# A change to a kernel

A Trainium2 kernel in raw Bass. Each change is traced through the code before it is run; then its result is given, and at the end why.

## The inputs

From the reference program:

~~~python
D_MODEL = 1024
BATCH = 1
SEQ = 512
DEPTH = 1
DEC_BATCH = 8
DEC_SEQ = 16
PAST_LEN = 1024
CHUNK = 64
GM_CHUNK = 128
GM_HEADS = 8
GM_HEAD_DIM = 128
GM_WIDTH = GM_HEADS * GM_HEAD_DIM
SSD_HEADS = 16
SSD_HEAD_DIM = 64
SSD_WIDTH = SSD_HEADS * SSD_HEAD_DIM
SSD_GROUPS = 2
SSD_STATE = 128
CONV_W = 4
CONV_DIM = SSD_WIDTH + 2 * SSD_GROUPS * SSD_STATE
D_MIX = GM_WIDTH + SSD_WIDTH
D_IN_PROJ = 2 * GM_WIDTH + SSD_WIDTH + CONV_DIM + SSD_HEADS
D_FF = 2816
N_MOD = 9
EPS = 1e-6
kernel_name = "hymba_gmlp_ssd_macaron_adaln_stream"
_drawn_inputs = setup_inputs
def setup_inputs(seed: int = 0) -> dict:
    key = jax.random.key(seed)
    ks = jax.random.split(key, 25)
    f32 = jnp.float32
    def nrm(k, shape, s):
        return jax.random.normal(k, shape, f32) * s
    dt0 = jnp.exp(jax.random.uniform(ks[17], (DEPTH, SSD_HEADS), f32, math.log(1e-3), math.log(1e-1)))
    return {
        "x_prompt": nrm(ks[0], (BATCH, SEQ, D_MODEL), 1.0),
        "x_sample": nrm(ks[1], (DEC_BATCH, DEC_SEQ, D_MODEL), 1.0),
        "state_ssm": nrm(ks[2], (DEPTH, DEC_BATCH, SSD_HEADS, SSD_HEAD_DIM, SSD_STATE), 0.1),
        "state_conv": nrm(ks[3], (DEPTH, DEC_BATCH, CONV_W - 1, CONV_DIM), 0.5),
        "c_prompt": nrm(ks[4], (BATCH, D_MODEL), 1.0),
        "c_sample": nrm(ks[5], (DEC_BATCH, D_MODEL), 1.0),
        "w_ada": nrm(ks[6], (DEPTH, D_MODEL, N_MOD * D_MODEL), 0.5 * D_MODEL ** -0.5),
        "b_ada": nrm(ks[7], (DEPTH, N_MOD * D_MODEL), 0.02),
        "norm_g": 1.0 + nrm(ks[8], (DEPTH, 3, D_MODEL), 0.02),
        "ffn_w1": nrm(ks[9], (DEPTH, 2, D_MODEL, 2 * D_FF), D_MODEL ** -0.5),
        "ffn_w2": nrm(ks[10], (DEPTH, 2, D_FF, D_MODEL), D_FF ** -0.5),
        "w_in": nrm(ks[11], (DEPTH, D_MODEL, D_IN_PROJ), D_MODEL ** -0.5),
        "gm_norm_g": 1.0 + nrm(ks[12], (DEPTH, GM_WIDTH), 0.02),
        "gm_ws": nrm(ks[13], (DEPTH, GM_HEADS, GM_CHUNK, GM_CHUNK), GM_CHUNK ** -0.5),
        "gm_b": 1.0 + nrm(ks[14], (DEPTH, GM_HEADS, GM_CHUNK), 0.02),
        "conv_w": nrm(ks[15], (DEPTH, CONV_W, CONV_DIM), CONV_W ** -0.5),
        "conv_b": nrm(ks[16], (DEPTH, CONV_DIM), 0.02),
        "dt_bias": dt0 + jnp.log(-jnp.expm1(-dt0)),
        "a_log": jnp.log(jax.random.uniform(ks[18], (DEPTH, SSD_HEADS), f32, 1.0, 16.0)),
        "d_skip": 1.0 + nrm(ks[19], (DEPTH, SSD_HEADS), 0.1),
        "ssd_norm_g": 1.0 + nrm(ks[20], (DEPTH, SSD_WIDTH), 0.02),
        "w_out": nrm(ks[21], (DEPTH, D_MIX, D_MODEL), D_MIX ** -0.5),
        "final_norm_g": 1.0 + nrm(ks[22], (D_MODEL,), 0.02),
        "w_ada_final": nrm(ks[23], (D_MODEL, 2 * D_MODEL), 0.5 * D_MODEL ** -0.5),
        "b_ada_final": nrm(ks[24], (2 * D_MODEL,), 0.02),
    }
def setup_inputs(seed=0):
    import zlib
    import numpy as np
    out = dict(_drawn_inputs(seed))
    spreads = {}
    factors = {'gm_norm_g': 8.398,
     'gm_b': 46.035,
     'd_skip': 5.295,
     'ssd_norm_g': 32.939,
     'final_norm_g': 2.875,
     'b_ada_final': 2.833}
    for name, (base, spread) in spreads.items():
        noise = np.random.default_rng([zlib.crc32(name.encode()), seed]).standard_normal(out[name].shape)
        drawn = base * np.exp(spread * noise) if base else spread * noise
        out[name] = __import__('jax').numpy.asarray(drawn.astype(out[name].dtype))
    for name, factor in factors.items():
        out[name] = (out[name] * factor).astype(out[name].dtype)
    return out
~~~

## The kernel

This version passes the check below. Parts that the changes do not touch are left out, as marked.

~~~python
from contextlib import ExitStack
import concourse.bass as bass
from concourse import mybir
F32 = mybir.dt.float32
F32R = mybir.dt.float32r
ACT = mybir.ActivationFunctionType
ALU = mybir.AluOpType
AX = mybir.AxisListType
P = 128
D_MODEL = 1024
SEQ = 512
DEC_BATCH = 8
DEC_SEQ = 16
TOK = SEQ + DEC_BATCH * DEC_SEQ
HALF = TOK // 2
BANK = 512
# ... lines 17 to 22 left out
FF_TILES = D_FF // P
PARTS = (4, 4, 4, 4, 3, 3)
PART0 = (0, 4, 8, 12, 16, 19)
PLAIN = 2
KQ = KD // 2
WB = KQ * P
SLOTS = 7
# ... lines 30 to 72 left out
def trunk_program(nc, x_prompt, x_sample, state_ssm, state_conv, c_prompt, c_sample, w_ada, b_ada, norm_g,
# ... lines 74 to 100 left out
    after = sb("after", [P, 2, P])
# ... lines 102 to 105 left out
    sq = sb("sq", [P, TOK])
# ... lines 107 to 130 left out
    slots += [sb(f"slot{i}", [P, 2 * WB], F32R, reg) for i in range(4, SLOTS - 1)]
# ... lines 132 to 143 left out
    slots.append(sb(f"slot{SLOTS - 1}", [P, 2 * WB], F32R, reg))
# ... lines 145 to 227 left out
    blk_hi, blk_lo, blk_done, s_sum = sem("blk_hi"), sem("blk_lo"), sem("blk_done"), sem("s_sum")
    snap, c_sum, silu_done, hidp_done, down_used = (
        sem("snap"), sem("c_sum"), sem("silu_done"), sem("hidp_done"), sem("down_used"))
# ... lines 231 to 315 left out
    snaps = {"s0": sq[:, 0:HALF], "p7": sq[:, HALF:TOK], "s1": rT[:, 0:HALF], "s2": rT[:, HALF:TOK]}
    c11, c21, c22 = silg[:, 0:HALF], hidp[:, 0:HALF], hidp[:, HALF:TOK]
    w_bank, z_bank = acc[0][:, 0:HALF], acc[0][:, BANK:BANK + HALF]
    x_bank = [pC[:, i * BANK:i * BANK + HALF] for i in range(2)]
# ... lines 320 to 359 left out
    N_PAIR = FF_TILES
    PART_OF = [part for part, kh in enumerate(PARTS) for _ in range(kh)]
    BLK_PAIR, BLK_DOWN, JOB_PAIR, JOB_DOWN, JOB_END = [], [], [], [], []
    for part, kh in enumerate(PARTS):
        for _ in range(kh):
            BLK_PAIR.append(JOB_END[-1] if JOB_END else 0)
            JOB_PAIR.append(len(JOB_END))
            JOB_END.append(BLK_PAIR[-1] + (4 if len(BLK_PAIR) <= PLAIN else SLOTS))
# ... lines 368 to 370 left out
    NB, JOBS = JOB_END[-1], len(JOB_END)
# ... lines 372 to 374 left out
    for p, b in enumerate(BLK_PAIR):
        for j in range(4 if p < PLAIN else SLOTS):
            BLOCK[b + j] = ("plain" if p < PLAIN else "wino", p, FIRST_ROLES[j] if p == PLAIN else j)
# ... lines 378 to 380 left out
    DUO_ROWS = ({1: 0, 2: 1, 5: 2, 7: 3, 9: 4, 11: 5, 13: 6, 15: 7, 16: 8, 18: 9, 19: 10, 21: 11}, {3: 16, 7: 17})
# ... lines 382 to 393 left out
    def slot_of(fi, b, lo, cols):
        return slots[SLOT_OF[fi][b % SLOTS]][:, lo * WB:lo * WB + cols]
# ... lines 396 to 412 left out
    def wino_before(fi, p):
        return fi * (N_PAIR - PLAIN) + p - PLAIN
# ... lines 415 to 417 left out
    def down_halves(fi, part, d):
        if d == 2 and third_beside(fi, part):
            p = PART0[part] + PARTS[part] - 1
            return x_bank[(p + 1) % 2], x_bank[p % 2]
# ... lines 422 to 472 left out
    def _(sp):
        def first_col(col):
            return col if isinstance(col, int) else sp.snap(col)
# ... lines 476 to 482 left out
        def load_duo(duo, js=range(2)):
            m = ADA_FIRST + 2 * duo
            src, c = (wada, m) if m < ADA_MAIN else (wadaf, m - ADA_MAIN)
            if duo == DUO_GAP[0] + 1:
                sp.wait_ge(blk_done, BLK_DOWN[-1])
            elif not lane_of(duo):
# ... lines 489 to 492 left out
        def load_job(fi, r):
            w = raw[raw_of(fi, r)]
            done = raw_in[raw_of(fi, r)]
            if r >= 2:
                sp.wait_ge(blk_lo, fi * NB + JOB_END[r - 2])
# ... lines 498 to 521 left out
        def load_first(s):
# ... lines 523 to 526 left out
            elif s >= 3:
# ... lines 528 to 550 left out
        load_ffn(0, 2, {JOB_PAIR[g] + 2 + int(g < N_PAIR - 1 and PART_OF[g + 1] != PART_OF[g]): duo + 1
                        for g, duo in DUO_ROWS[0].items()})
# ... lines 553 to 555 left out
        sp.wait_ge(blk_lo, NB)
# ... lines 557 to 610 left out
    def _(pool):
# ... lines 612 to 637 left out
        def norm_samples(m, used0, shift, scale):
# ... lines 639 to 648 left out
            for j in range(KD):
# ... lines 650 to 659 left out
                if m == 0:
                    pool.wait_ge(mod_ready, j // 2 + 1)
                    st.done(nc.gpsimd.tensor_tensor(out=tv, in0=tv, in1=per_stream[0], op=ALU.mult))
                    nc.gpsimd.tensor_tensor(out=tv, in0=tv, in1=per_stream[1], op=ALU.add).then_inc(tms_ready, 1)
# ... lines 664 to 666 left out
                if m == 3 and j:
                    pool.wait_ge(prod_ready, 2 * KD + j + 1)
                    st.done(nc.gpsimd.tensor_tensor(out=tv, in0=tv, in1=per_stream[0], op=ALU.mult))
                    nc.gpsimd.tensor_tensor(out=tv, in0=tv, in1=per_stream[1], op=ALU.add).then_inc(tms_ready, 1)
# ... lines 671 to 681 left out
                nc.gpsimd.tensor_tensor(out=to, in0=tv, in1=per_stream[1], op=ALU.add).then_inc(tms_ready, 1)
        norm_samples(0, None, 0, KD)
        pool.wait_ge(blk_done, BLK_DOWN[-1])
# ... lines 685 to 720 left out
    def _(pe):
# ... lines 722 to 769 left out
        def mean_square(m):
# ... lines 771 to 781 left out
            if j is not None:
                for c in range(TT):
                    if c == 0:
                        pe.wait_ge(sqhalf_ready, j + 1)
                    elif c == HALF // P:
# ... lines 787 to 825 left out
        def duo_rows(duo):
# ... lines 827 to 830 left out
            elif not lane_of(duo):
# ... lines 832 to 870 left out
        def plain_first(fi):
            g = fi * NB
            order = [j // 2 + KQ * (j % 2) for j in range(KD)] if fi else FIRST_TILE
            rows, cols = (FIRST_ROWS, FIRST_COLS) if fi == 0 else ({}, {})
            for j, k in enumerate(order):
# ... lines 876 to 881 left out
                    keep_clock(4)
                pe.wait_ge(nhi_ready, 2 * fi * KD + j + 1)
                for d, lo, a in ((0, 0, hn_hi), (0, 1, hn_hi), (1, 0, hn_hi), (0, 0, hn_lo), (1, 0, hn_lo), (1, 1, hn_hi)):
                    b = 2 * odd + d
                    if a is hn_lo and d == 0:
                        pe.wait_ge(hn_ready, 2 * fi * KD + j + 1)
                    if a is hn_hi and kk == 0:
                        pe.wait_ge(blk_lo if lo else blk_hi, g + b + 1)
                    ends = (d, lo, a) in ((0, 0, hn_lo), (1, 1, hn_hi))
                    w = slot_of(fi, b, lo, WB)[:, kk * P:(kk + 1) * P]
                    for h in range(2):
                        last = mm(half(acc[d], h), w, a[:, k * TOK + h * HALF:k * TOK + (h + 1) * HALF],
                                  start=(j == 0 and a is hn_hi and lo == 0), stop=(j == KD - 1 and ends))
                        if j == KD - 1 and ends:
                            last.then_inc(blk_done, 1)
        def plain_pair(fi, p):
            b = BLK_PAIR[p]
            for d in range(2):
                for odd in range(2):
                    j = 2 * d + odd
                    pe.wait_ge(blk_lo, fi * NB + b + j + 1)
                    if odd == 0:
                        pe.wait_ge(silu_done if d == 0 else hidp_done, fi * N_PAIR + p)
                    whi_, wlo_ = (slot_of(fi, b + j, lo, WB) for lo in range(2))
                    for kk in range(KQ):
                        k = odd * KQ + kk
                        for t, (w, a) in enumerate(((whi_, hn_hi), (whi_, hn_lo), (wlo_, hn_hi))):
                            for h in range(2):
                                last = mm(half(acc[d], h), w[:, kk * P:(kk + 1) * P],
                                          a[:, k * TOK + h * HALF:k * TOK + (h + 1) * HALF],
                                          start=(k == 0 and t == 0), stop=(k == KD - 1 and t == 2))
                    last.then_inc(blk_done, 1)
        def product(fi, b, out, block, first, groups=None):
            pe.wait_ge(blk_lo, fi * NB + b + 1)
            whi_, wlo_ = (slot_of(fi, b, lo, WB) for lo in range(2))
            for kk in range(KQ):
                if groups is not None:
                    pe.wait_ge(t_ready, groups + kk + 1)
                a_hi, a_lo = block(kk)
                for t, (w, a) in enumerate(((whi_, a_hi), (whi_, a_lo), (wlo_, a_hi))):
                    last = mm(out, w[:, kk * P:(kk + 1) * P], a, start=(first and kk == 0 and t == 0),
                              stop=(kk == KQ - 1 and t == 2), skip_group_check=not first)
            last.then_inc(blk_done, 1)
        def wino_pair(fi, p, cols):
            b, n, x = BLK_PAIR[p], wino_before(fi, p), x_bank[p % 2]
            pe.wait_ge(silu_done, fi * N_PAIR + p - 1)
            product(fi, b, x, b11, True)
            if cols is not None and p > PLAIN:
                duo_cols(cols)
            if p == PLAIN:
                pe.wait_ge(silu_done, fi * N_PAIR + p)
                product(fi, b + 1, w_bank, b21, True)
                if cols is not None:
                    duo_cols(cols)
                pe.wait_ge(snap, 4 * n + 1)
                product(fi, b + 2, x, t2, False, 6 * fi)
                product(fi, b + 3, z_bank, t3, True)
                pe.wait_ge(snap, 4 * n + 2)
                pe.wait_ge(t_ready, 6 * fi + KQ + 2)
                product(fi, b + 4, x, t1, False)
                pe.wait_ge(snap, 4 * n + 3)
                product(fi, b + 5, z_bank, t4, False)
                pe.wait_ge(snap, 4 * n + 4)
                product(fi, b + 6, x, b22, False)
                return
# ... lines 947 to 953 stand in the diff
            pe.wait_ge(snap, 4 * n + 2)
            product(fi, b + 3, z_bank, t4, False)
            pe.wait_ge(snap, 4 * n + 3)
            product(fi, b + 4, x, t1, False)
            product(fi, b + 5, w_bank, b21, True)
            pe.wait_ge(snap, 4 * n + 4)
            product(fi, b + 6, x, b22, False)
        def first_downs(fi, part):
            b, kt, third = fi * NB + BLK_DOWN[part], PARTS[part], third_beside(fi, part)
            other = kt - 1 if kt == KQ - 1 else kt - 2
            pe.wait_ge(hid_ready, fi * N_PAIR + PART0[part] + kt - 1)
            for stretch in range(2):
                for d in range(3 if third else 2):
                    end = other if d else kt - 1
                    ks = range(end, kt) if stretch else range(end)
                    a = down_halves(fi, part, d)
                    beside = range(1 if third and d == 2 and not stretch else 2)
                    w = [slot_as(fi, BLK_DOWN[part] + d, lo) for lo in range(2)]
                    if 0 in ks:
                        pe.wait_ge(blk_lo, b + d + 1)
                        if d == 0:
                            wait(pe, down_used, (fi * len(PARTS) + part) * KD)
                        elif d == 1:
                            pe.wait_ge(c_sum, 3 * (wino_before(fi, PART0[part] + kt - 1) + 1))
                    elif d == 0:
                        pe.wait_ge(hid_ready, fi * N_PAIR + PART0[part] + kt)
                    left = [(k, t, h) for k in ks for t in range(3) for h in beside]
                    if third and d == 2 and stretch:
                        left += [(k, t, 1) for k in range(end) for t in range(3)]
                        left.sort(key=lambda x: (x[2], x[0]))
                    for k, t, h in left:
                        last = mm(a[h], w[t // 2][:, k, :],
                                  (hid_hi, hid_lo)[t % 2][:, k * TOK + h * HALF:k * TOK + (h + 1) * HALF],
                                  start=(k == 0 and t == 0), stop=(k == kt - 1 and t == 2))
                    if kt - 1 in ks:
                        last.then_inc(blk_done, 1)
        TURNS = {3: {12: 0}, 4: {12: 1}, 5: {6: 2}, 6: {0: 3, 12: 4}, 7: {9: 5}}
        def z_tile(f):
            pe.wait_ge(prod_ready, 3 * KD + f + 1)
            pe.wait_ge(tms_ready, 3 * KD + f + 2)
            if f == KD - 1:
                pe.wait_ge(rms_sqrt, 5)
            else:
                wait(pe, z_rowed, f)
            for c in range(TT):
                last = nc.tensor.transpose(z_bank_of(f)[:, c * P:(c + 1) * P], tmp[f % 2][:, c * P:(c + 1) * P],
                                           ident[:, :])
            last.then_inc(z_tr, 1)
        def shift_row(kind, fs=range(KD)):
            pe.wait_ge(down_used, 2 * len(PARTS) * KD - 1 + kind)
            for f in fs:
                v = sh_wide[:, f * P:(f + 1) * P] if kind else modc[:, 9 * KD + f, 0:1].broadcast_to([P, P])
                last = nc.tensor.transpose(shift_rows[kind][:, f * P:(f + 1) * P], v, ident[:, :])
            last.then_inc(r_tr, 1)
        def down(fi, part, d):
            b, kt, a = BLK_DOWN[part] + d, PARTS[part], down_halves(fi, part, d)
            before = (fi * len(PARTS) + part) * KD
            pe.wait_ge(blk_lo, fi * NB + b + 1)
            if d == 1:
                pe.wait_ge(c_sum, 3 * (wino_before(fi, PART0[part] + kt - 1) + 1))
            else:
                wait(pe, down_used, before + max(d - 1 - int(third_beside(fi, part) and d < 5), 0))
            halves_first = part == len(PARTS) - 1 and d == KD - 1
            w = [slot_as(fi, b, lo) for lo in range(2)]
            ks = [(k, t, h) for k in range(kt) for t in range(3) for h in range(2)]
# ... lines 1019 to 1023 left out
            for j, (k, t, h) in enumerate(ks):
                if j in turned:
                    z_tile(turned[j])
                if d == 0 and t == 0 and h == 0 and k in (0, kt - 1):
                    pe.wait_ge(hid_ready, fi * N_PAIR + PART0[part] + (kt if k else kt - 1))
# ... lines 1029 to 1033 left out
            last.then_inc(blk_done, 1)
        def ffn(fi):
            cols = None
            for part, kh in enumerate(PARTS):
                for p in range(PART0[part], PART0[part] + kh):
                    if p == 0:
                        plain_first(fi)
                    elif p < PLAIN:
# ... lines 1042 to 1046 left out
                    cols = DUO_ROWS[fi].get(p)
# ... lines 1048 to 1165 left out
        for s in range(LAST_P):
# ... lines 1167 to 1169 left out
            def inner(k, s=s):
# ... lines 1171 to 1175 left out
                elif k == YO_AT and s + 1 == LAST_P:
# ... lines 1177 to 1277 left out
        def ws_two(k):
            if k < Y_LAG:
                y_tile(KD - Y_LAG + k)
            elif k < Y_LAG + KD // 2:
# ... lines 1282 to 1322 left out
    def _(act):
        st = Steps(act, act_step)
        A = nc.scalar.activation
        def hi(n, i=0):
# ... lines 1327 to 1330 left out
            if isinstance(i, int) and n < 2:
                act.wait_ge(blk_done, NB - 3 + n)
# ... lines 1333 to 1337 left out
        def blk(fi, b):
            if b >= NB:
                return
            kind, p, j = BLOCK[b]
            if kind == "wino" and j in S_AT:
                act.wait_ge(s_sum, 4 * wino_before(fi, p) + (FIRST_S_AT if p == PLAIN else S_AT)[j])
            elif fi == 0 and kind == "plain" and p == 0:
                act.wait_ge(first_in[j // 2], 32)
            else:
                act.wait_ge(raw_in[raw_of(fi, job_of(b))], raw_count(fi, job_of(b)))
            if b >= SLOTS:
                act.wait_ge(blk_done, fi * NB + b - SLOTS + 1)
            elif fi:
                act.wait_ge(unit_done, U_OY if b < 3 else U_END)
            A(slot_as(fi, b, 0), source_of(fi, b), ACT.Copy).then_inc(blk_hi, 1)
# ... lines 1353 to 1432 left out
                    shifted(1, order, j + 1, shift)
                high(1, order, j)
            prod0[0] += KD
            tms0[0] += KD
        act.wait_ge(c_in, 32)
        A(c_sil[:, :], c_row[:, :], ACT.Silu).then_inc(c_silu, 1)
        act.dma_start(b_row[0:N_MOD * KD, :], b_ada[0].rearrange("(r c) -> r c", c=P)).then_inc(setup_in, 16)
        act.dma_start(b_row[N_MOD * KD:MODT, :], b_ada_final.rearrange("(r c) -> r c", c=P)).then_inc(setup_in, 16)
        for r, src in ((R_NORM, norm_g[0].rearrange("a (r c) -> (a r) c", c=P)),
                       (R_FINAL, final_norm_g.rearrange("(r c) -> r c", c=P)),
                       (R_SSDN, ssd_norm_g[0].rearrange("(r c) -> r c", c=P)),
                       (R_CW, conv_w[0].rearrange("a (r c) -> (a r) c", c=P)),
                       (R_CB, conv_b[0].rearrange("(r c) -> r c", c=P))):
            act.dma_start(p_row[r:r + src.shape[0], :], src).then_inc(setup_in, 16)
        def copy_c():
            act.wait_ge(masks_done, 1)
            act.wait_ge(c_tr, 1)
            c_cols = pB[:, 0:KD * NSTR].rearrange("p (k c) -> p k c", c=NSTR)
            A(c_f32[:, :, 0:NSTR], c_cols, ACT.Copy).then_inc(c_used, 1)
        for c in range(TT):
            act.wait_ge(x_in[c], 16)
            A(hn_lo[:, 0:D_MODEL], x_row[c][:, :], ACT.Square, accum_out=rcol[:, c:c + 1]).then_inc(tok_sq, 1)
            act.wait_ge(tok_sq, c + 1)
            if c == 1:
                copy_c()
        act.wait_ge(masks_done, 1)
        A(rcol[:, :], rcol[:, :], ACT.Sqrt, bias=eps_t[:, 0:1], scale=1.0 / D_MODEL).then_inc(rms_sqrt, 1)
        copy_r(0)
        def duo_row(duo):
            lane = lane_of(duo)
            act.wait_ge(d_mm, duo + 1 + int(duo in DUO_GAP))
            if not lane:
                wait(act, d_tr, duo)
            A(srow[:, lane * ADA_COLS:(lane + 1) * ADA_COLS], q_rows[lane], ACT.Copy).then_inc(d_row, 1)
        def t_high(fi, kk):
            act.wait_ge(t_sum, 3 * (KQ * fi + kk + 1))
            A(t_part(0, kk, 0, 1), t2_f(kk), ACT.Copy)
            A(t_part(0, kk, 1, 3), t34_f(kk)[:, :], ACT.Copy).then_inc(thi_ready, 1)
        def t1_high(fi):
            act.wait_ge(blk_done, fi * NB + BLK_PAIR[PLAIN])
            for q in range(2):
                A(hn_hi[:, 2 * q * TOK:2 * (q + 1) * TOK].rearrange("p (k x) -> p k x", k=2)[:, :, HALF:TOK],
                  t1_two(q), ACT.Copy).then_inc(thi_ready, 1)
        def hid_high(fi, p):
            act.wait_ge(hidp_done, fi * N_PAIR + p + 1)
            A(tile(hid_hi, p - PART0[PART_OF[p]]), hidp[:, :], ACT.Copy).then_inc(hhi_ready, 1)
        def plain_pair(fi, p):
            b = BLK_PAIR[p]
            act.wait_ge(blk_done, fi * NB + b + 2)
            A(split2(silg[:, :]), halves(acc[0]), ACT.Silu).then_inc(silu_done, 1)
            if p == 0:
                t_high(fi, 0)
                blk(fi, b + 7)
                t_high(fi, 1)
                hid_high(fi, p)
                blk(fi, b + 8)
                return
            t_high(fi, 2)
            blk(fi, b + 5)
            t_high(fi, 3)
            blk(fi, b + 6)
            t1_high(fi)
        def wino_pair(fi, p):
            b, n = BLK_PAIR[p], wino_before(fi, p)
            x = x_bank[p % 2]
# ... lines 1498 to 1504 stand in the diff
                snapshot("s1", x, 3)
                blk(fi, b + 5)
                blk(fi, b + 6)
                snapshot("p7", z_bank, 4)
                hid_high(fi, p - 1)
                blk(fi, b + 7)
                snapshot("s2", x, 5)
# ... lines 1512 to 1517 stand in the diff
                blk(fi, b + 8)
                snapshot("s1", x, 3)
                blk(fi, b + 9)
                blk(fi, b + 10)
# ... lines 1522 to 1533 stand in the diff
                for p in range(PART0[part], PART0[part] + kh):
                    if p < PLAIN:
# ... lines 1536 to 1542 stand in the diff
                    st.done(A(vecs[:, 1, :], vecs[:, 1, :], ACT.Exp))
                if part == last_part:
                    sqrt_table()
                for d in range(KD):
                    blk(fi, BLK_DOWN[part] + d + 7)
                    if part < last_part:
                        continue
                    if fi == 0 and d in (5, 6):
                        hi(d - 5)
                    if fi == 1 and d > 2:
                        for n in {3: (0,), 4: (1, 2), 5: (3,), 6: (4,), 7: (5,)}[d]:
                            z_row(n)
                    wait(act, sq_added, squares + d - fi)
                    if d == KD - 1:
                        last_square((1, 4)[fi], x0[0] + d + 1)
                        continue
                    act.wait_ge(x_ready, x0[0] + d + 1)
                    A((rT if fi == 1 and d % 2 == 0 else sq)[:, :], tile(xT, d), ACT.Square).then_inc(sq_ready, 1)
                    if fi == 1:
                        if d == 0:
                            act.wait_ge(mod_ready, 6)
                        z_prompt(d)
            x0[0] += KD
        x0 = [0]
        norm_first()
        for b in range(4, SLOTS):
            blk(0, b)
        ffn(0, 0)
        rms_root(1)
        copy_r(1)
        act.wait_ge(mod_ready, 5)
        norm(1, 0, 3 * KD)
        for q in range(2):
            duo_row(DUO_GAP[0] + q)
        hi(U_X + 2)
        act.wait_ge(st_tr, 3)
        A(stT[:, :, :], pB[:, BANK:BANK + CT * 24].rearrange("p (j r) -> p j r", r=24), ACT.Copy).then_inc(st_done, 1)
        done(U_X)
        A(split2(sq[0:2 * QUAD, :]), halves(pC)[0:2 * QUAD], ACT.Copy).then_inc(dt_rowed, 1)
        def softplus():
            act.wait_ge(dt_z_ready, 1)
            st.done(A(dt_e[:, :], dt_z[:, :], ACT.Abs))
            st.done(A(dt_e[:, :], dt_e[:, :], ACT.Exp, scale=-1.0))
            A(dt_e[:, :], dt_e[:, :], ACT.Ln, bias=1.0).then_inc(dt_e_ready, 1)
        def xbc_in(n, i, j):
            p = n % 2
            b = j % 2
            done(n, i)
            wait(act, conv_done, i * 2 + (j - 1))
            A(xpad[b][:, 3:3 + HALF], acc[p][:, 0:HALF], ACT.Copy)
            A(xpad[b][:, 3 + HALF:PAD_P], acc[p][:, BANK:BANK + SEQ - HALF], ACT.Copy)
            A(by_stream(xpad[b][:, PAD_P:PAD], PAD_S)[:, :, 3:PAD_S],
              by_stream(acc[p][:, BANK + SEQ - HALF:BANK + HALF]), ACT.Copy).then_inc(acc_free[p], 1)
        def xbc_out(n, i, j):
            b = j % 2
            act.wait_ge(conv_done, i * 2 + (j + 1))
            if j < XT_:
                dst = tmp[b]
                wait(act, conv_tr, i * 2 + (j - 1))
            else:
                dst = bcf[:, j - XT_, :]
            A(dst[:, 0:SEQ], cacc[:, 0:SEQ], ACT.Silu)
            A(by_stream(dst[:, SEQ:TOK]), by_stream(cacc[:, PAD_P:PAD], PAD_S)[:, :, 0:DEC_SEQ],
              ACT.Silu).then_inc(xcv_ready, 1)
        def conv_out(i, j):
            act.wait_ge(conv_tr, i * 2 + (j + 1))
# ... lines 1609 to 1766 left out
        for q in range(2):
            duo_row(DUO_GAP[1] + q)
        for b in range(4, SLOTS):
# ... lines 1770 to 1775 left out
    def _(dve):
        V = nc.vector
# ... lines 1778 to 1787 left out
        def add_gated(n, i, f, q, count_x):
# ... lines 1789 to 1795 left out
            ins = V.tensor_tensor(out=x, in0=x, in1=gated[:, :], op=ALU.add)
# ... lines 1797 to 1800 left out
        def gated_prompt(x, a, q, f, s, e):
            p = s % HALF
            return V.scalar_tensor_tensor(out=x[:, s:e], in0=a[s // HALF][:, p:p + e - s], scalar=gate[:, q, f * GRP:f * GRP + 1],
                                          in1=x[:, s:e], op0=ALU.mult, op1=ALU.add)
# ... lines 1805 to 1808 left out
        def add_samples(x):
            return V.tensor_tensor(out=x[:, SEQ:TOK], in0=x[:, SEQ:TOK], in1=xadd[:, SEQ:TOK], op=ALU.add)
# ... lines 1811 to 1822 left out
        def first_sum(fi, b):
            w = raw[raw_of(fi, job_of(b))]
            dve.wait_ge(raw_in[raw_of(fi, job_of(b))], raw_count(fi, job_of(b)))
            if wino_before(fi, BLOCK[b][1]):
                dve.wait_ge(blk_lo, last_low[4])
            s_add(s1w[:, :], w[:, 2 * WB:3 * WB], w[:, 3 * WB:4 * WB], ALU.add)
        def second_sum(fi, b):
            w = raw[raw_of(fi, job_of(b))]
            dve.wait_ge(s_sum, 4 * wino_before(fi, BLOCK[b][1]) + 1)
            s_add(w[:, 2 * WB:3 * WB], w[:, 0:WB], w[:, 2 * WB:3 * WB], ALU.subtract)
        def third_sum(fi, b):
            n = wino_before(fi, BLOCK[b][1])
            if n:
                dve.wait_ge(blk_lo, last_low[2])
            dve.wait_ge(s_sum, 4 * n + (1 if BLOCK[b][1] == PLAIN else 2))
            s_add(s2w[:, :], s1w[:, :], raw[raw_of(fi, job_of(b))][:, 0:WB], ALU.subtract)
        def first_sums(fi, b):
            if b not in BLOCK or BLOCK[b][0] != "wino" or BLOCK[b][2] or BLOCK[b][1] == PLAIN or (fi, b) in summed:
                return
            summed.add((fi, b))
# ... lines 1843 to 1845 left out
        def blk(fi, b):
            if b >= NB:
                return
            kind, p, j = BLOCK[b]
            w = raw[raw_of(fi, job_of(b))]
            if kind == "wino":
                n = wino_before(fi, p)
                first_sums(fi, b)
                if j == 1 and p > PLAIN:
                    third_sum(fi, b)
                if j == 3:
                    dve.wait_ge(s_sum, 4 * n + 3)
                    dve.wait_ge(blk_lo, fi * NB + b - 2)
                    s_add(w[:, 0:WB], w[:, WB:2 * WB], s2w[:, :], ALU.subtract)
            dve.wait_ge(blk_hi, fi * NB + b + 1)
            V.tensor_tensor(out=slot_as(fi, b, 1), in0=source_of(fi, b), in1=slot_as(fi, b, 0).bitcast(F32),
                            op=ALU.subtract).then_inc(blk_lo, 1)
            if kind == "wino":
                last_low[j] = fi * NB + b + 1
        def add_square(k, square=sq):
            dve.wait_ge(sq_ready, k + 1)
            V.tensor_tensor(out=ssum[:, :], in0=ssum[:, :], in1=square[:, :], op=ALU.add).then_inc(sq_added, 1)
# ... lines 1868 to 1907 left out
        def norm(m, shift, scale):
# ... lines 1909 to 1914 left out
            for f in range(KD):
# ... lines 1916 to 1922 left out
                V.scalar_tensor_tensor(out=tile(hn_lo, f), in0=tmp[f % 2][:, :], scalar=modc[:, shift + f, 0:1],
                                       in1=tile(hn_hi, f).bitcast(F32), op0=ALU.add, op1=ALU.subtract
# ... lines 1925 to 1928 left out
        V.tensor_reduce(out=quadsum[:, :], in_=ident[:, :].rearrange("p (q c) -> p c q", c=QUAD),
                        axis=AX.X, op=ALU.add).then_inc(quads_done, 1)
# ... lines 1931 to 1939 left out
        def duo_sum(duo):
# ... lines 1941 to 1945 left out
            st.done(V.tensor_tensor(out=out, in0=part[:, 0], in1=bias.broadcast_to([P, 2, 2, NSTR]), op=ALU.add))
            V.tensor_tensor(out=out, in0=part[:, 1], in1=out, op=ALU.add).then_inc(d_sum, 1)
        def first_scale(q):
            for s in (2 * q, 2 * q + 1):
                dve.wait_ge(ch_tr, s + 1)
                m = 2 * FIRST_CHUNK[s]
                V.tensor_tensor(out=modc[:, m:m + 2, :], in0=ch_cols[s % 2].rearrange("p (f c) -> p f c", c=NSTR),
                                in1=b_col[:, m:m + 2].unsqueeze(2).broadcast_to([P, 2, NSTR]), op=ALU.add
# ... lines 1954 to 1957 left out
            V.scalar_tensor_tensor(out=v, in0=v, scalar=1.0, in1=g, op0=ALU.add, op1=ALU.mult).then_inc(mod_ready, 1)
            dve.wait_ge(mod_ready, q + 1)
        def norm_scale(row, scale):
            g = par[:, row:row + KD].unsqueeze(2).broadcast_to([P, KD, NSTR])
            v = modc[:, scale:scale + KD, :]
            return V.scalar_tensor_tensor(out=v, in0=v, scalar=1.0, in1=g, op0=ALU.add, op1=ALU.mult)
        def spread_gate(q, factor):
            v = modc[:, (3 * q + 2) * KD:(3 * q + 3) * KD, :]
            g = gate[:, q, :].rearrange("p (f g) -> p f g", f=KD)
            V.tensor_scalar(out=g[:, :, 0:GRP - DEC_BATCH],
                            in0=v[:, :, 0:1].broadcast_to([P, KD, GRP - DEC_BATCH]),
                            scalar1=factor, scalar2=None, op0=ALU.mult)
            st.done(V.tensor_scalar(out=g[:, :, GRP - DEC_BATCH:GRP], in0=v[:, :, 1:NSTR],
                                    scalar1=factor, scalar2=None, op0=ALU.mult))
        def t_sums(fi, kk):
            a, b, n = hn_f(kk), hn_f(kk + KQ), 3 * (KQ * fi + kk)
            if kk >= 2:
                dve.wait_ge(t_ready, 6 * fi + kk - 1)
            V.tensor_tensor(out=t1_f(kk), in0=half_of(a, 1), in1=half_of(a, 0), op=ALU.subtract).then_inc(t_sum, 1)
            V.tensor_tensor(out=half_of(t34_f(kk), 0), in0=half_of(b, 1), in1=half_of(a, 1), op=ALU.subtract)
            dve.wait_ge(t_sum, n + 1)
            V.tensor_tensor(out=t2_f(kk), in0=half_of(b, 1), in1=t1_f(kk), op=ALU.subtract).then_inc(t_sum, 1)
            dve.wait_ge(t_sum, n + 2)
            V.tensor_tensor(out=half_of(t34_f(kk), 1), in0=half_of(b, 0), in1=t2_f(kk), op=ALU.subtract
                            ).then_inc(t_sum, 1)
        def t_low(fi, kk):
            dve.wait_ge(thi_ready, 6 * fi + kk + 1)
            V.tensor_tensor(out=t_part(1, kk, 0, 1), in0=t2_f(kk), in1=t_part(0, kk, 0, 1).bitcast(F32),
                            op=ALU.subtract)
            V.tensor_tensor(out=t_part(1, kk, 1, 3), in0=t34_f(kk)[:, :], in1=t_part(0, kk, 1, 3).bitcast(F32),
                            op=ALU.subtract).then_inc(t_ready, 1)
        def t1_low(fi):
            for q in range(2):
                dve.wait_ge(thi_ready, 6 * fi + KQ + q + 1)
                dst, high = (t[:, 2 * q * TOK:2 * (q + 1) * TOK].rearrange("p (k x) -> p k x", k=2)[:, :, HALF:TOK]
                             for t in (hn_lo, hn_hi))
                V.tensor_tensor(out=dst, in0=t1_two(q), in1=high.bitcast(F32), op=ALU.subtract).then_inc(t_ready, 1)
        def hid_low(fi, p):
            dve.wait_ge(hhi_ready, fi * N_PAIR + p + 1)
            i = p - PART0[PART_OF[p]]
            V.tensor_tensor(out=tile(hid_lo, i), in0=hidp[:, :], in1=tile(hid_hi, i).bitcast(F32), op=ALU.subtract
                            ).then_inc(hid_ready, 1)
        def gated_pair(fi, p):
            dve.wait_ge(blk_done, fi * NB + BLK_PAIR[p] + 4)
            dve.wait_ge(silu_done, fi * N_PAIR + p + 1)
            V.tensor_tensor(out=split2(hidp[:, :]), in0=split2(silg[:, :]), in1=halves(acc[1]), op=ALU.mult
                            ).then_inc(hidp_done, 1)
        def plain_pair(fi, p):
            b = BLK_PAIR[p]
            if p == 0:
                t_sums(fi, 0)
                t_sums(fi, 1)
                gated_pair(fi, p)
                t_low(fi, 0)
                blk(fi, b + 7)
                t_low(fi, 1)
                hid_low(fi, p)
                blk(fi, b + 8)
                return
            first_sum(fi, b + 4)
            t_sums(fi, 2)
            third_sum(fi, b + 4)
            t_sums(fi, 3)
            t_low(fi, 2)
            blk(fi, b + 5)
            t_low(fi, 3)
            blk(fi, b + 6)
# ... lines 2025 to 2036 stand in the diff
                    duo_sum(cols)
                blk(fi, b + 7)
                dve.wait_ge(blk_done, fi * NB + b + 6)
            else:
                blk(fi, b + 7)
                blk(fi, b + 8)
                if cols is not None:
                    duo_sum(cols)
                blk(fi, b + 9)
                dve.wait_ge(blk_done, fi * NB + b + 4)
                dve.wait_ge(snap, 4 * n + 3)
            dve.wait_ge(hid_ready, fi * N_PAIR + p)
            V.tensor_tensor(out=c21, in0=snaps["s1"], in1=z_bank, op=ALU.add).then_inc(c_sum, 1)
            if p == PLAIN:
                blk(fi, b + 8)
                blk(fi, b + 9)
            blk(fi, b + 10)
            dve.wait_ge(snap, 4 * n + 4)
            V.tensor_tensor(out=c22, in0=snaps["s2"], in1=snaps["p7"], op=ALU.add).then_inc(c_sum, 1)
# ... lines 2056 to 2067 stand in the diff
        def down(fi, part, d, q, between):
            b, last = fi * NB + BLK_DOWN[part] + d, part == len(PARTS) - 1
            used = (down_used, (fi * len(PARTS) + part) * KD + d + 1)
            a = down_halves(fi, part, d)
            if last:
                wait(dve, x_ready, 2 * KD * fi + d)
            if last and d == KD - 1:
                add_gated_by_halves((1, 4)[fi], a, q, (blk_done, b + 1), used, between)
                return
            dve.wait_ge(blk_done, b + 1)
            x = tile(xT, d)
            gated_samples(a, q, d)
            gated_prompt(x, a, q, d, 0, HALF)
            gated_prompt(x, a, q, d, HALF, SEQ).then_inc(down_used, 1)
            dve.wait_ge(*used)
            ins = add_samples(x)
            if last:
                ins.then_inc(x_ready, 1)
            else:
                st.done(ins)
        def ffn(fi, q, sq0):
            cols = None
            for part, kh in enumerate(PARTS):
                for p in range(PART0[part], PART0[part] + kh):
                    if p < PLAIN:
                        plain_pair(fi, p)
                    else:
                        wino_pair(fi, p, cols)
                    if fi == 1 and p == 0:
                        duo_sum(DUO_GAP[1])
                        duo_sum(DUO_GAP[1] + 1)
                    cols = DUO_ROWS[fi].get(p)
                if part == 0 and fi == 0:
                    dve.wait_ge(d_sum, 2)
                    spread_gate(0, 0.5)
                if part == 2 and fi == 1:
                    dve.wait_ge(d_sum, DUOS)
                    norm_scale(R_FINAL, 10 * KD).then_inc(mod_ready, 1)
                if part == len(PARTS) - 1:
                    dve.wait_ge(ssum_zero, 1 + 2 * fi)
                for d in range(KD):
                    down(fi, part, d, q, lambda: add_square(sq0 + KD - 2 - fi, sq))
                    if part == len(PARTS) - 1 and fi == 1:
                        if d == KD - 1:
                            dve.wait_ge(x_ready, 2 * KD + d + 1)
                            dve.wait_ge(z_tr, d - 1)
                            V.tensor_scalar(out=tmp[d % 2][:, 0:SEQ], in0=xT[:, d * TOK:d * TOK + SEQ],
                                            scalar1=modc[:, 10 * KD + d, 0:1], scalar2=None, op0=ALU.mult
                                            ).then_inc(prod_ready, 1)
                    if part == len(PARTS) - 1 and 0 < d < KD - 1:
                        if fi == 0:
                            add_square(sq0 + d - 1)
                        elif d < KD - 2:
                            add_square(sq0 + d - 1, (rT, sq)[(d - 1) % 2])
                    for n in LOWS_BESIDE[d] if third_beside(fi, part) else (d,):
                        blk(fi, BLK_DOWN[part] + n + 7)
                    if d == 0 and cols is not None:
                        duo_sum(cols)
                        cols = None
                    if part == len(PARTS) - 1 and d == 2 and fi == 0:
                        dve.wait_ge(d_sum, DUO_GAP[0])
                        spread_gate(1, 1.0)
                        v = modc[:, 3 * KD:4 * KD, :]
                        V.tensor_tensor(out=v[:, :, 1:NSTR], in0=v[:, :, 1:NSTR],
                                        in1=v[:, :, 0:1].broadcast_to([P, KD, DEC_BATCH]), op=ALU.subtract)
# ... lines 2133 to 2136 left out
        for b in range(4, SLOTS):
# ... lines 2138 to 2144 left out
        V.tensor_tensor(out=dtw[:, :, QUAD:2 * QUAD], in0=dtw_raw[:, :, :],
                        in1=dtw[:, :, 0:QUAD].bitcast(F32), op=ALU.subtract).then_inc(dtw_ready, 1)
# ... lines 2147 to 2149 left out
        def xbc(n, i, j):
# ... lines 2151 to 2160 left out
            st.done(V.tensor_scalar(out=cacc[:, 0:CONV_N], in0=xpad[b][:, 0:CONV_N], scalar1=w[0],
                                    scalar2=par[:, bass.ds(i * 2 + (R_CB + j), 1)], op0=ALU.mult, op1=ALU.add))
            for k in range(1, CONV_W):
                ins = V.scalar_tensor_tensor(out=cacc[:, 0:CONV_N], in0=xpad[b][:, k:k + CONV_N], scalar=w[k],
                                             in1=cacc[:, 0:CONV_N], op0=ALU.mult, op1=ALU.add)
# ... lines 2166 to 2170 left out
            elif j == 0:
# ... lines 2172 to 2187 left out
        for j in range(XT_, CT):
            if j == DT_AT:
                dve.wait_ge(dt_tr, 1)
                V.tensor_tensor(out=by_tile(dt_z),
                                in0=pC[:, 0:TT * QUAD].rearrange("p (c h) -> p c h", h=QUAD)[:, :, 16:32],
                                in1=per_head[0], op=ALU.add).then_inc(dt_z_ready, 1)
                st.done(V.tensor_scalar(out=vecs[:, 1, :], in0=vecs[:, 1, :], scalar1=-1.0, scalar2=None,
                                        op0=ALU.mult))
            if j == DT_AT + 1:
                dve.wait_ge(dt_e_ready, 1)
                st.done(V.scalar_tensor_tensor(out=dt_v[:, :], in0=dt_z[:, :], scalar=0.0, in1=dt_e[:, :],
                                               op0=ALU.max, op1=ALU.add))
# ... lines 2200 to 2229 left out
        def add_before(s):
# ... lines 2231 to 2234 left out
            st.done(V.tensor_tensor(out=yt2, in0=yt2, in1=yt1, op=ALU.add))
        def add_within(s):
            c, g, h0, x = parts(s)
            dve.wait_ge(y_mm, s + 1)
            V.tensor_tensor(out=x, in0=yt2, in1=y_bank[int(s > ST * SSD_G)][:, 0:BANK], op=ALU.add).then_inc(y_done, 1)
# ... lines 2240 to 2243 left out
        V.tensor_tensor(out=dt_er[:, :], in0=dt_a[:, :], in1=dt_z, op=ALU.subtract).then_inc(dta_lo, 1)
# ... lines 2245 to 2252 left out
        for s in range(ST * SSD_G):
# ... lines 2254 to 2273 left out
            if c:
                V.tensor_tensor(out=hs, in0=hs, in1=pC[:, BANK:2 * BANK], op=ALU.add).then_inc(hst_ready, 1)
# ... lines 2276 to 2287 left out
        def state_add(j):
            dve.wait_ge(h1_mm, j + 1)
            V.tensor_tensor(out=h1(j), in0=h1(j), in1=acc_h1[:, :].rearrange("p (b n) -> p b n", n=NSTATE), op=ALU.add
# ... lines 2291 to 2347 left out
        def v_norm(h, between=None):
# ... lines 2349 to 2352 left out
            st.done(V.tensor_reduce(out=stat[:, 0, :], in_=pv, axis=AX.X, op=ALU.add))
            st.done(V.tensor_scalar(out=stat[:, 1, :], in0=stat[:, 0, :], scalar1=-1.0 / P, scalar2=None, op0=ALU.mult))
            V.tensor_tensor(out=vc, in0=pv, in1=stat[:, 1, :].unsqueeze(2).broadcast_to([P, TT, P]), op=ALU.add
# ... lines 2356 to 2359 left out
            V.tensor_reduce(out=stat[:, 2, :], in_=sq[:, :].rearrange("p (c n) -> p c n", c=TT), axis=AX.X, op=ALU.add
# ... lines 2361 to 2368 left out
        def gm_out(h):
            bias = gm_bias[:, bass.ds(h * P, P)]
            dve.wait_ge(mix_mm, h + 1)
            V.tensor_tensor(out=gmp[:, 0:SEQ].rearrange("p (c t) -> p c t", c=ST),
                            in0=pC[:, 0:SEQ].rearrange("p (c t) -> p c t", c=ST),
                            in1=bias.unsqueeze(1).broadcast_to([P, ST, P]), op=ALU.add)
            V.tensor_tensor(out=by_stream(gmp[:, SEQ:TOK]), in0=by_stream(pC[:, SEQ:TOK]),
                            in1=bias[:, 0:DEC_SEQ].unsqueeze(1).broadcast_to([P, DEC_BATCH, DEC_SEQ]), op=ALU.add
# ... lines 2377 to 2437 left out
        for b in range(4, SLOTS):
# ... lines 2439 to 2442 left out
        def rows(c, a, b):
            return V.scalar_tensor_tensor(out=y_row[:, c, a:b], in0=y_row[:, c, a:b], scalar=rcol[:, c:c + 1],
                                          in1=shift_rows[int(c == ST)][:, a:b], op0=ALU.mult, op1=ALU.add)
# ... lines 2446 to 2479 left out
~~~

## The check

Each version is built for the chip and then run in the instruction-level simulator with its race detector on. The run must end, and the outputs must be finite and agree with the reference within bounds. A version can fail by a data race, a semaphore race, a deadlock, NaN or inf, wrong values, a read of memory that it has not written, or a refusal by the build. The simulator fills memory that was never written with NaN and refuses most reads of bytes that still belong to an earlier tile. The race detector takes semaphore waits and drains, with what follows from them, as order. Queue order serves between TensorE's matmuls and transposes, except in the row-tile case below; on another engine it does not order a compute instruction's write after an earlier compute instruction's read, whatever the distance. It also counts as data races, when nothing orders them, two engines on one PSUM bank and 32-partition quadrant, reads included; two matmuls from different row tiles of one tiling mode into one bank and quadrant; and two Pool instructions in which different Q7 cores both read or both write the same 16 partitions, the cores being counted from each operand's start partition. A wait on an engine's compute instruction covers its earlier compute instructions. Most reads of SBUF or PSUM bytes last written under another tensor's name are refused, padding included.

## Change 1, to the kernel above

~~~diff
--- before.py
+++ after.py
@@ -947,7 +947,7 @@
             if PART_OF[p] != PART_OF[p - 1]:
                 pe.wait_ge(down_used, (fi * len(PARTS) + PART_OF[p]) * KD)
             else:
-                pe.wait_ge(c_sum, 3 * n)
+                pe.wait_ge(c_sum, 3 * n - int(p == PLAIN + 1))
             product(fi, b + 1, z_bank, t3, True)
             pe.wait_ge(snap, 4 * n + 1)
             product(fi, b + 2, x, t2, False)
@@ -1498,7 +1498,8 @@
             def snapshot(name, bank, done):
                 act.wait_ge(blk_done, fi * NB + b + done)
                 A(snaps[name], bank, ACT.Copy).then_inc(snap, 1)
-            snapshot("s0", x, 1)
+            if p != PLAIN + 1:
+                snapshot("s0", x, 1)
             if p == PLAIN:
                 blk(fi, b + 3)
                 blk(fi, b + 4)
@@ -1512,6 +1513,15 @@
                 blk(fi, b + 8)
                 blk(fi, b + 9)
                 blk(fi, b + 10)
+            elif p == PLAIN + 1:
+                blk(fi, b + 6)
+                act.wait_ge(c_sum, 3 * n)
+                snapshot("p7", z_bank, 2)
+                hid_high(fi, p - 1)
+                snapshot("s1", x, 3)
+                for j in range(7, 11):
+                    blk(fi, b + j)
+                snapshot("s2", x, 5)
             else:
                 blk(fi, b + 7)
                 snapshot("p7", z_bank, 2)
@@ -1522,12 +1532,19 @@
                 snapshot("s2", x, 5)
             blk(fi, b + 11)
             blk(fi, b + 12)
-            act.wait_ge(c_sum, 3 * (n + 1))
+            if p == PLAIN:
+                if p in DUO_ROWS[fi]:
+                    duo_row(DUO_ROWS[fi][p])
+                act.wait_ge(c_sum, 3 * n + 1)
+                snapshot("s0", x_bank[(p + 1) % 2], SLOTS + 1)
+            else:
+                act.wait_ge(c_sum, 3 * (n + 1))
             A(silg[:, 0:HALF], c11, ACT.Silu)
             act.wait_ge(blk_done, fi * NB + b + 7)
             A(silg[:, HALF:TOK], x, ACT.Silu).then_inc(silu_done, 1)
-            blk(fi, b + 13)
-            hid_high(fi, p)
+            if p > PLAIN:
+                blk(fi, b + 13)
+                hid_high(fi, p)
         def ffn(fi, squares):
             last_part = len(PARTS) - 1
             for part, kh in enumerate(PARTS):
@@ -1536,7 +1553,7 @@
                         plain_pair(fi, p)
                     else:
                         wino_pair(fi, p)
-                    if p in DUO_ROWS[fi]:
+                    if p in DUO_ROWS[fi] and p != PLAIN:
                         duo_row(DUO_ROWS[fi][p])
                 if part == last_part and fi == 0:
                     act.wait_ge(setup_in, 16 * (7 + 3))
@@ -2025,12 +2042,19 @@
             second_sum(fi, b + 4)
             t1_low(fi)
             blk(fi, b + 7)
+        def first_c11(fi, p):
+            n = wino_before(fi, p)
+            dve.wait_ge(blk_done, fi * NB + BLK_PAIR[p] + 2)
+            dve.wait_ge(snap, 4 * n + 1)
+            dve.wait_ge(hidp_done, fi * N_PAIR + p)
+            V.tensor_tensor(out=c11, in0=snaps["s0"], in1=w_bank, op=ALU.add).then_inc(c_sum, 1)
         def wino_pair(fi, p, cols):
             b, n = BLK_PAIR[p], wino_before(fi, p)
             if p == PLAIN:
                 blk(fi, b + 4)
                 gated_pair(fi, p - 1)
                 blk(fi, b + 5)
+                first_c11(fi, p)
                 hid_low(fi, p - 1)
                 blk(fi, b + 6)
                 if cols is not None:
@@ -2056,12 +2080,12 @@
             blk(fi, b + 11)
             if p > PLAIN:
                 dve.wait_ge(blk_done, fi * NB + b + 6)
-            dve.wait_ge(hidp_done, fi * N_PAIR + p)
-            V.tensor_tensor(out=c11, in0=snaps["s0"], in1=w_bank, op=ALU.add).then_inc(c_sum, 1)
+                dve.wait_ge(hidp_done, fi * N_PAIR + p)
+                V.tensor_tensor(out=c11, in0=snaps["s0"], in1=w_bank, op=ALU.add).then_inc(c_sum, 1)
             blk(fi, b + 12)
             first_sums(fi, b + 14)
             dve.wait_ge(silu_done, fi * N_PAIR + p + 1)
-            dve.wait_ge(c_sum, 3 * n + 2)
+            dve.wait_ge(c_sum, 3 * n + 2 + int(p == PLAIN))
             V.tensor_tensor(out=hidp[:, :], in0=silg[:, :], in1=hidp[:, :], op=ALU.mult).then_inc(hidp_done, 1)
             blk(fi, b + 13)
             hid_low(fi, p)
~~~

### Trace

1. The hunks in order:
   - PE `wino_pair`, p = 3: the `c_sum` wait drops from 3n to 3n-1, before `t3` is written into `z_bank`.
   - ACT: "s0" is skipped at the top for p = 3.
   - ACT: a new p = 3 branch runs `blk(b+6)`, a `c_sum` wait, p7, `hid_high(p-1)`, s1, `blk` 7 to 10, s2.
   - ACT tail, p = 2: `duo_row`, wait `c_sum` 3n+1, then pair 3's "s0" from `x_bank[1]`. `blk(b+13)` and `hid_high` are dropped there.
   - ACT `ffn`: the outer `duo_row` is skipped for p = 2.
   - DVE: `first_c11` runs early at p = 2, after `blk(b+5)`.
   - DVE tail: c11 stays late only for p > 2, and the product's `c_sum` wait becomes 3n+3 for p = 2.

2. Block numbers: pairs 0 and 1 take four blocks each, so pair 2 has b = 8 and pair 3 has b = 15. In ffn 0, n = 0 and 1; in ffn 1, n = 20 and 21.

3. Does every `c_sum` threshold still name the right sum?
   - Pair 2 used to count c21, c22, c11. It now counts c11 = 1, c21 = 2, c22 = 3.
   - ACT waits 1 before `Silu` on c11, which is right. The DVE product waits 3, so c21 and c22 are both complete.
   - Pair 3 keeps c21 = 4, c22 = 5, c11 = 6. ACT waits 6 and the product waits 3·1+2 = 5.
   - In ffn 1, 20 earlier pairs leave 60, so pair 2 gives 61, 62, 63. All increments are DVE's, at the same total of three per pair.

4. Is PE's weaker wait enough? Pair 3 waits for 2 (62 in ffn 1) before `product(fi, b + 1, z_bank, t3, True)`. The last reader of `z_bank` in pair 2 is c21, now number 2. c22 reads only `snaps["s2"]` and `snaps["p7"]`, both SBUF. `w_bank` is rewritten at b+5, and its reader c11 is number 1. The order holds for both banks.

5. Does early c11 have its operands?
   - `first_c11` waits `blk_done` b+2 = 10, the finish of b21 in `w_bank`, and `snap` 4n+1, the first snapshot.
   - c11 overwrites `silg[:, 0:HALF]`. Its prior reader is `gated_pair(1)`, and `hidp_done` ≥ 2 covers that.
   - `w_bank` is acc[0]'s first bank. PE meanwhile writes x at b+2 and `z_bank` at b+3, which are other banks, and ACT reads x or z.
   - The Trainium skill's PSUM page makes collisions a matter of bank and quadrant, so these do not meet.

6. Can `silg` still be shared by the later readers? ACT writes its second half after `hid_high(1)`, which waited for `hidp_done` 2. At pair 3 the late c11 waits `hidp_done` 3, the product of pair 2 that read `silg`. Closed.

7. The snapshot counts: pair 2 gives s0 = 1, s1 = 2, p7 = 3, s2 = 4, and the advanced s0 is 5.
   - Pair 3 then gives p7 = 6, s1 = 7, s2 = 8, and 4n+1..4n+4 with n = 1 are 5..8.
   - PE waits 5 before b+2 overwrites x, 6 before b+3 into z, 7 before b+4 and 8 before b+6, each matching its snapshot.
   - DVE waits 7 for s1, then 8. Pair 4 resumes with s0 = 9. ffn 1 starts from 80 and repeats the pattern.

8. Are the snapshot buffers free?
   - "s0" of pair 3 overwrites `sq[:, 0:HALF]`, read by c11 of pair 2, and `c_sum` ≥ 1 covers that read.
   - p7, s1 and s2 are overwritten after `act.wait_ge(c_sum, 3 * n)` = 3, past c21 and c22.
   - Pair 4's s0 follows ACT's wait for 6 in pair 3.

9. Can the advanced s0 block for ever? It waits `blk_done` b+8 = 16, the first product of pair 3.
   - PE there waits `silu_done` ≥ 2, already met by pairs 0 and 1, not pair 2's `Silu`.
   - It also needs `blk_lo` 16, DVE's `blk(b+7)`, which stands before c21. ACT supplied that high part before s2.
   - The product writes `x_bank[1]`, while pair 2's late `Silu` reads `x_bank[0]`. `blk_done` b+7 = 15 is already below 16.

10. What of `duo_row(1)`, the ffn 0 entry `2: 1`?
    - PE in pair 3 runs `duo_cols` after its first product, before b+1. Placed behind pair 3's p7, `duo_row` would starve it; here it stands before the s0 snapshot.
    - It waits for `d_mm`. PE's `duo_rows` call and body are left out, but the printed PE work up to the end of pair 2 needs snapshots up to 4, all earlier on ACT.
    - In ffn 1 the keys are 3 and 7, so nothing moves. The outer exclusion prevents a second call.

11. Are the moved blocks all issued once? Pair 2's dropped `blk(b+13)` is 21; pair 3's `blk(b+6)` is 15+6 = 21. Then come 22..25 from `range(7, 11)`, then b+11 = 26, b+12 = 27, and b+13 = 28 in pair 3's tail. No gap or repeat. Block 21 waits `blk_done` 15, the end of pair 2. Any `s_sum` it needs is issued by DVE no later than `blk` of j = 3, which is block 18.

12. The late `hid_high(2)`: DVE finishes pair 2 with `blk(b+13)` and then `hid_low(2)`, which waits `hhi_ready` 3. ACT reaches `hid_high(2)` after p7, which needs PE's block 16. That needs `blk_lo` 17, i.e. DVE's `blk(b+8)`, and `c_sum` 2, both earlier on DVE; s0 (snap 5) is needed only by the next product. No cycle. c21 of pair 3 overwrites `hidp` only after `hid_ready` 3, so both readers are done.

13. Further down pair 3: s1 needs `blk_done` 18 with `blk_lo` 18 ready, and s2 needs 20 with `blk_lo` 20 ready, both from pair 2's loop on DVE. `blk(b+10)` waits `blk_done` 19, reached after p7. DVE's `blk(b+7)` follows ACT's, issued after s1. The down blocks' raw loads wait at most `blk_lo` 22, which DVE gives with block 21 before them.

14. DVE's new early stall: PE's b and b+1 need `blk_lo` 9 and 10, issued before, and `silu_done` 2. ACT's s0 is first in its pair. Neither needs `hid_low(1)`, which now comes after c11. `duo_cols(0)` stands after b+1 in PE.

15. No tensor, shape or engine role is new. The riskiest new access is the advanced "s0" write into `sq`, closed by `act.wait_ge(c_sum, 3 * n + 1)` together with c11 now being first. The left-out duo helpers are the remaining doubt. The forecast is a clean run with unchanged values.

Verdict before the run: it passes the check (chance of passing: 88 in 100).

### Result

The version passed the check. It also gave the right result on a Trainium2 chip.

## Why change 1 passed

A near version failed with a data race:

~~~text
RaceCondition: Single-core race (core 0)
WRITE(sq) without proper synchronization with prior op READ(sq) which is DVE instruction #99, but this WRITE is only synchronized with DVE instructions through #97.
Prior Instruction I-13475 : DVE TensorTensor wait:S[snap]>=4 out=[dt.float32@tmp1_set+320:[[640, 128], [1, 320]]] in=[dt.float32@rT_set+320:[[640, 128], [1, 320]], dt.float32@sq_set+320:[[640, 128], [1, 320]]] op=AluOpType.add  update:S[c_sum]++1
Current Instruction I-10809 : ACT Activation wait:S[blk_done]>=17 out=[dt.float32@sq_set+320:[[640, 128], [1, 320]]] in=[dt.float32@acc0_set+512:[[1024, 128], [1, 320]], 0, 1, 0] func=ActivationFunctionType.Copy  update:S[snap]++1
~~~

From that version to this one:

~~~diff
--- before.py
+++ after.py
@@ -1516,4 +1516,5 @@
             elif p == PLAIN + 1:
                 blk(fi, b + 6)
+                act.wait_ge(c_sum, 3 * n)
                 snapshot("p7", z_bank, 2)
                 hid_high(fi, p - 1)
~~~

The weak point is the snapshot "p7" of pair 3, which overwrites `sq[:, HALF:TOK]`. In the kernel before the change, PE waited for `c_sum` 3n before its product into `z_bank`, so `blk_done` for that product also implied that c22 of pair 2 had read the old "p7". ACT had the order directly as well, from `act.wait_ge(c_sum, 3 * (n + 1))` in its tail of pair 2, which the change lowers to `3 * n + 1`, enough for c11 alone. The change moves c11 to first place and relaxes PE to `3 * n - int(p == PLAIN + 1)`, which is 2 for n = 1. The counts are now c11 = 1, c21 = 2, c22 = 3, so PE waits for c21, enough for `z_bank`, but not for c22.

ACT's own `act.wait_ge(c_sum, 3 * n)` waits for 3 and restores the order for the SBUF buffers.

The near version lacks exactly that line. Its message names the pair: a DVE add waiting `snap` >= 4 and reading `sq_set+320` and `rT_set+320`, which is c22 of pair 2, against an ACT Copy waiting `blk_done` >= 17 and writing `sq_set+320`, which is "p7" of pair 3 (15 + 2). The write was ordered only through DVE #97, while the reader is #99; #97 is later than c21, since `blk(fi, b + 8)`, `blk(fi, b + 9)` and `blk(fi, b + 10)` stand between c21 and c22. The rule, that a write needs semaphore order after another engine's read, comes from the check and the message.

The trace in hindsight. The forecast was right. Step 8 decided it: "p7, s1 and s2 are overwritten after `act.wait_ge(c_sum, 3 * n)` = 3", together with steps 3 and 4. Step 15 ranked the advanced "s0" as riskiest; the near run failed at "p7", which step 8 had already closed. Some claims rested on left-out lines: the duo helpers in step 10, the `S_AT` values behind step 11's `s_sum` remark, and in step 13 the raw loads that "wait at most `blk_lo` 22", since the down job sizes are not printed. The pass settles that none of these blocks or races here; it does not prove the bound of 22.

To carry over. When waits are relaxed because one bank or one sum is free sooner, check every later write that took its order from them, directly or through another engine, here the snapshot buffers in SBUF, and look for a direct wait that replaces them.
